# A change to a kernel

A Trainium2 kernel in Tile for eight cores. Each change is traced through the code before it is run; then its result is given, and at the end why.

## The inputs

From the reference program:

~~~python
D_MODEL = 2048
BATCH = 1
SEQ = 512
DEPTH = 1
HEAD_DIM = 128
N_Q_HEADS = 8
N_KV_HEADS = 2
Q_GROUP = N_Q_HEADS // N_KV_HEADS
ATTN_W = N_Q_HEADS * HEAD_DIM
KV_W = N_KV_HEADS * HEAD_DIM
Q_BLOCK = 128
ROPE_AXIS_DIM = HEAD_DIM // 2
ROPE_THETA = 10000.0
GRID_W = 64
CONV_W = D_MODEL // 2
CONV_K = 3
OFF_Q = 0
OFF_K = OFF_Q + ATTN_W
OFF_V = OFF_K + KV_W
OFF_CH = OFF_V + KV_W
OFF_CB = OFF_CH + CONV_W
OFF_CC = OFF_CB + CONV_W
OFF_GA = OFF_CC + CONV_W
OFF_GC = OFF_GA + D_MODEL
W_IN = OFF_GC + D_MODEL
PEER_HEADS = 8
PEER_N_KEYS = 128
PEER_N_EXPERTS = PEER_N_KEYS * PEER_N_KEYS
PEER_DK = 256
PEER_HALF = PEER_DK // 2
PEER_TOPK = 16
PEER_CHUNK = 128
PLE_DIM = 256
EPS = 1e-6
kernel_name = 'hybrid_gqa_shortconv_peer_encoder_block'
_drawn_inputs = setup_float32
def setup_float32(seed: int = 0) -> dict:
    key = jax.random.key(0)
    ks = jax.random.split(key, 20)
    f32 = jnp.float32
    nrm = lambda k, shape, s: jax.random.normal(k, shape, f32) * s
    gain = lambda k, shape: 1.0 + 0.05 * jax.random.normal(k, shape, f32)
    return {
        'x': nrm(ks[0], (BATCH, SEQ, D_MODEL), 1.0),
        'p': nrm(ks[1], (DEPTH, BATCH, SEQ, PLE_DIM), 1.0),
        'g_mix': gain(ks[2], (DEPTH, D_MODEL)),
        'w_in': nrm(ks[3], (DEPTH, D_MODEL, W_IN), D_MODEL ** -0.5),
        'g_q': gain(ks[4], (DEPTH, HEAD_DIM)),
        'g_k': gain(ks[5], (DEPTH, HEAD_DIM)),
        'conv_w': nrm(ks[6], (DEPTH, CONV_K, CONV_W), CONV_K ** -0.5),
        'w_attn_out': nrm(ks[7], (DEPTH, ATTN_W, D_MODEL), ATTN_W ** -0.5),
        'w_conv_out': nrm(ks[8], (DEPTH, CONV_W, D_MODEL), CONV_W ** -0.5),
        'w_out': nrm(ks[9], (DEPTH, D_MODEL, D_MODEL), D_MODEL ** -0.5),
        'g_ffn': gain(ks[10], (DEPTH, D_MODEL)),
        'w_peer_q': nrm(ks[11], (DEPTH, D_MODEL, PEER_HEADS * PEER_DK), D_MODEL ** -0.5),
        'peer_sub_keys': nrm(ks[12], (DEPTH, PEER_HEADS, 2, PEER_N_KEYS, PEER_HALF), PEER_HALF ** -0.5),
        'peer_u': nrm(ks[13], (DEPTH, PEER_N_EXPERTS, D_MODEL), D_MODEL ** -0.5),
        'peer_v': nrm(ks[14], (DEPTH, PEER_N_EXPERTS, D_MODEL), PEER_HEADS ** -0.5),
        'g_ple': gain(ks[15], (DEPTH, D_MODEL)),
        'w_ple': nrm(ks[16], (DEPTH, PLE_DIM, D_MODEL), PLE_DIM ** -0.5),
        'w_ple_gate': nrm(ks[17], (DEPTH, D_MODEL, D_MODEL), D_MODEL ** -0.5),
    }
def setup_float32(seed=0):
    import zlib
    import numpy as np
    out = dict(_drawn_inputs(seed))
    spreads = {}
    factors = {'g_q': 8.0, 'g_k': 7.56, 'g_ple': 6.606}
    for name, (base, spread) in spreads.items():
        noise = np.random.default_rng([zlib.crc32(name.encode()), seed]).standard_normal(out[name].shape)
        drawn = base * np.exp(spread * noise) if base else spread * noise
        out[name] = __import__('jax').numpy.asarray(drawn.astype(out[name].dtype))
    for name, factor in factors.items():
        out[name] = (out[name] * factor).astype(out[name].dtype)
    return out
def setup_inputs():
    return {k: jnp.asarray(v).astype(jnp.bfloat16) for k, v in setup_float32(0).items()}
~~~

## The kernel

This version passes the check below. Parts that the changes do not touch are left out, as marked.

~~~python
import contextlib
import numpy as np
import concourse.bass as bass
from concourse import mybir
from concourse.libnrt import PhysicalAddress
from concourse.replica_groups import get_dma_mask_from_physical, logical_to_physical_core_id
BF = mybir.dt.bfloat16
FP16 = mybir.dt.float16
F32 = mybir.dt.float32
U32 = mybir.dt.uint32
ALU = mybir.AluOpType
ACTF = mybir.ActivationFunctionType
AX = ("core_a", "core_b", "hbm")
GROUPS = [list(range(8))]
K = 1024
EPS = 1e-6
NWARM = 12
SEQ, D = 512, 2048
OFF_K, OFF_V, OFF_CH, OFF_CB, OFF_CC, OFF_GA, OFF_GC = 1024, 1280, 1536, 2560, 3584, 4608, 6656
def input_shard_spec():
    return {
        "p": (None, None, AX, None),
        "conv_w": (None, None, AX),
        "w_attn_out": (None, None, AX),
        "w_conv_out": (None, None, AX),
        "w_out": (None, AX, None),
        "w_peer_q": (None, None, AX),
        "peer_sub_keys": (None, AX, None, None, None),
        "peer_u": (None, AX, None),
        "peer_v": (None, AX, None),
    }
def _tables():
    inv = 10000.0 ** (-np.arange(0, 64, 2, dtype=np.float32) / 64.0)
    p = np.arange(128)
    row = np.stack([2 * i + p // 64 for i in range(4)], 1).astype(np.float32)
    ang = np.concatenate(
        [(row[:, :, None] * inv[None, None, :]).reshape(128, 128), (p % 64).astype(np.float32)[:, None] * inv[None, :]], 1
    )
    return np.concatenate([np.cos(ang), np.sin(ang)], axis=1).astype(np.float32)
def kernel(tc, ins, outs):
    nc = tc.nc
    out = outs[0]
    eye = np.concatenate([np.eye(128), np.tile(np.arange(128), (128, 1))], axis=1).astype(np.float16)
    eye_d = nc.inline_tensor(eye, name="eye")
    tab_d = nc.inline_tensor(_tables(), name="tables")
    tk = _tables().reshape(128, 2, 160)
    tabk_d = nc.inline_tensor(
        np.ascontiguousarray(
            np.stack(
                [np.concatenate([tk[:, :, 32 * i : 32 * i + 32], tk[:, :, 128:160]], 2).reshape(128, 128) for i in range(4)]
            )
        ),
        name="tablesk",
    )
    pid = nc.sync.partition_id()
    ktile = nc.sync.snap(pid % 4)
    ppid = nc.tensor.partition_id()
    ptok = nc.tensor.snap((ppid % 4) * 128)
    pslot = [nc.tensor.snap((ppid // 4) * 4 + i) for i in range(4)]
    kvo = nc.sync.snap((pid // 4) * 128)
    own = nc.sync.snap(pid * 128)
    own2 = nc.sync.snap(pid * 256)
    tok = nc.sync.snap(pid * 64)
    st = contextlib.ExitStack()
    with st:
        st.enter_context(tc.manual_schedule(engines={mybir.EngineType.PE, mybir.EngineType.SP}))
        mem = st.enter_context(tc.tile_pool(name="mem", bufs=1))
        psp = st.enter_context(tc.tile_pool(name="psp", bufs=8, space=bass.MemoryType.PSUM))
        def T(name, shape, dt, off):
            return mem.tile(shape, dt, name=name, offset=int(off))
        nps = [0]
        def P(dt=F32):
            nps[0] += 1
            n = 512 if dt == F32 else 1024
            return psp.tile([128, n], dt, name=f"ps{nps[0]}", tag="bank")
        B0 = 192 * K
        c16 = T("c16", [128, 256], FP16, 98 * K)
        tabs = T("tabs", [128, 320], F32, 96 * K)
        identb = T("identb", [128, 128], BF, B0)
        halfb = T("halfb", [128, 128], BF, B0 + 512)
        iota = T("iota", [128, 128], FP16, B0 + 768)
        onesb = T("onesb", [128, 128], BF, B0 + 1024)
        identf2 = T("identf2", [128, 128], F32, B0 + 1536)
        gv = T("gv", [128, 64], F32, B0 + 2048)
        keysT = T("keysT", [128, 2, 128], F32, B0 + 2304)
        xoT = T("xoT", [128, 16, 64], BF, B0 + 3328)
        x1 = T("x1", [128, 16, 64], F32, B0 + 5376)
        small = B0 + 9472
        epst = T("epst", [128, 1], F32, small + 800)
        nc.gpsimd.memset(epst[:], EPS)
        mhalf = T("mhalf", [128, 1], F32, small + 768)
        nc.gpsimd.memset(mhalf[:], -0.5)
        def rsqrt(dst, src, shape):
            nc.gpsimd.tensor_tensor(out=dst, in0=src, in1=mhalf[:].to_broadcast(shape), op=ALU.pow)
        gr = T("gr", [64, 128], BF, small)
        nc.vector.memset(gr[:], 0.0)
        warm = T("warm", [128, 1], F32, small + 928)
        nc.scalar.activation(out=warm[:], in_=epst[:], func=ACTF.Sqrt)
        xts = []
        w_in = ins["w_in"][0].rearrange("(k p) n -> p k n", p=128)
        wga = T("wga", [128, 16, 256], BF, 24 * K)
        def load_wga(ks):
            nc.sync.dma_start(out=wga[:, ks, :], in_=w_in[:, ks, bass.ds(own2 + OFF_GA, 256)])
        for i in range(4):
            if i == 3:
                load_wga(slice(0, 8))
            t = T(f"x{i}", [128, D], BF, 40 * K + 4 * K * i)
            nc.sync.dma_start(out=t[:], in_=ins["x"][0, 128 * i : 128 * (i + 1), :])
            xts.append(t)
            if i == 0:
                nc.sync.dma_start(out=c16[:], in_=eye_d[:, :])
            if i == 1:
                for k, nm in enumerate(("g_mix", "g_ffn", "g_ple")):
                    nc.sync.dma_start(out=gr[16 * k : 16 * k + 16, :], in_=ins[nm][0].rearrange("(a b) -> a b", b=128))
                nc.sync.dma_start(out=gr[50:53, :], in_=ins["conv_w"][0])
        def load_w(name, off, cols, base):
            t = T(name, [128, 16, cols], BF, base)
            nc.sync.dma_start(out=t[:], in_=w_in[:, :, bass.ds(off, cols)])
            return t
        load_wga(slice(8, 16))
        gqb = T("gqb", [128, 2, 128], BF, 101 * K)
        nc.sync.dma_start(out=gqb[:, 0, :], in_=ins["g_q"][0:1, :].to_broadcast([128, 128]))
        nc.sync.dma_start(out=gqb[:, 1, :], in_=ins["g_k"][0:1, :].to_broadcast([128, 128]))
        wkv = T("wkv", [128, 16, 256], BF, 0)
        for c, off in enumerate((kvo + OFF_K, kvo + OFF_V)):
            nc.sync.dma_start(out=wkv[:, :, 128 * c : 128 * (c + 1)], in_=w_in[:, :, bass.ds(off, 128)])
            if c == 0:
                tabk = T("tabk", [128, 128], F32, 109 * K)
                nc.sync.dma_start(out=tabk[:], in_=tabk_d[bass.ds(ktile, 1)].rearrange("a p f -> p (a f)"))
                nc.sync.dma_start(out=tabs[:], in_=tab_d[:, :])
        wq = load_w("wq", own, 128, 8 * K)
        wch = load_w("wch", own + OFF_CH, 128, 12 * K)
        wcc = load_w("wcc", own + OFF_CC, 128, 16 * K)
        wcb = load_w("wcb", own + OFF_CB, 128, 20 * K)
        nc.vector.memset(onesb[:], 1.0)
        identh = c16[:, 0:128]
        nc.gpsimd.tensor_copy(identb[:], identh)
        nc.gpsimd.tensor_copy(iota[:], c16[:, 128:256])
        wz = T("wz", [128, 512], BF, 144 * K)
        nc.gpsimd.memset(wz[:], 0.0)
        wps = P()
        for _ in range(NWARM):
            nc.tensor.matmul(wps[:], lhsT=wz[:, 0:128], rhs=wz[:], start=True, stop=True)
        gps = P(BF)
        nc.tensor.transpose(gps[:, 0:64], gr[:], identb[0:64, 0:64])
        identh2 = T("identh", [128, 128], FP16, B0 + 256)
        nc.gpsimd.tensor_copy(identh2[:], identh)
        nc.gpsimd.tensor_copy(identf2[:], identh)
        nc.gpsimd.tensor_scalar(out=halfb[:], in0=identh, scalar1=0.5, scalar2=None, op0=ALU.mult)
        gqk = T("gqk", [128, 2, 128], F32, 99 * K)
        gqs = T("gqs", [128, 2, 128], F32, 100 * K)
        nc.gpsimd.tensor_copy(gqk[:], gqb[:])
        gh = gqk[:].rearrange("p n (a h j) -> p (n a) h j", a=2, h=2)
        gsh = gqs[:].rearrange("p n (a h j) -> p (n a) h j", a=2, h=2)
        nc.gpsimd.tensor_scalar(out=gsh[:, :, 0, :], in0=gh[:, :, 1, :], scalar1=-1.0, scalar2=None, op0=ALU.mult)
        nc.gpsimd.tensor_copy(gsh[:, :, 1, :], gh[:, :, 0, :])
        ra = T("ra", [128, 4, 128], F32, 104 * K)
        rb = T("rb", [128, 4, 128], F32, 106 * K)
        rka = T("rka", [128, 1, 128], F32, 108 * K)
        rkb = T("rkb", [128, 1, 128], F32, 108 * K + 512)
        for dst, tb, g4, n, lo, nt in (
            (rka, tabk, gqk, 1, 0, 1), (rkb, tabk, gqs, 1, 64, 1), (ra, tabs, gqk, 0, 0, 4), (rb, tabs, gqs, 0, 160, 4),
        ):
            d5 = dst[:].rearrange("p i (a h j) -> p i a h j", a=2, h=2)
            g5 = g4[:, n, :].rearrange("p (a h j) -> p a h j", a=2, h=2)
            crow = tb[:, lo : lo + 32 * nt].rearrange("p (i j) -> p i j", j=32)
            ccol = tb[:, lo + 32 * nt : lo + 32 * nt + 32]
            for h in range(2):
                nc.gpsimd.tensor_tensor(
                    out=d5[:, :, 0, h, :], in0=crow, in1=g5[:, 0, h, :].unsqueeze(1).to_broadcast([128, nt, 32]),
                    op=ALU.mult,
                )
                nc.gpsimd.tensor_tensor(
                    out=d5[:, :, 1, h, :], in0=ccol.unsqueeze(1).to_broadcast([128, nt, 32]),
                    in1=g5[:, 1, h, :].unsqueeze(1).to_broadcast([128, nt, 32]), op=ALU.mult,
                )
        ssq = T("ssq", [128, 4, 2], F32, small + 256)
        rst = T("rst", [128, 4], F32, small + 288)
        hps = [P(FP16) for _ in range(8)]
        xns = [T(f"xn{i}", [128, D], FP16, 128 * K + 4 * K * i) for i in range(4)]
        def square(i):
            ca = 1152 if i == 3 else 1472
            nc.scalar.activation(out=xns[i][:, 0:ca], in_=xts[i][:, 0:ca], func=ACTF.Square, accum_out=ssq[:, i, 0:1])
            nc.vector.scalar_tensor_tensor(
                out=xns[i][:, ca:D], in0=xts[i][:, ca:D], scalar=1.0, in1=xts[i][:, ca:D], op0=ALU.mult, op1=ALU.mult,
                accum_out=ssq[:, i, 1:2],
            )
        def norm_stat(i):
            nc.vector.tensor_tensor(out=ssq[:, i, 0:1], in0=ssq[:, i, 0:1], in1=ssq[:, i, 1:2], op=ALU.add)
            nc.scalar.activation(
                out=ssq[:, i, 0:1], in_=ssq[:, i, 0:1], func=ACTF.Sqrt, scale=1.0 / D, bias=epst[:]
            )
        def norm_mult(i):
            nc.vector.reciprocal(rst[:, i : i + 1], ssq[:, i, 0:1])
            for cs in (slice(0, 1024), slice(1024, D)) if i == 3 else (slice(0, D),):
                nc.vector.tensor_scalar(
                    out=xns[i][:, cs], in0=xts[i][:, cs], scalar1=rst[:, i : i + 1], scalar2=None, op0=ALU.mult
                )
        def x_transposes(i):
            for dt in range(16):
                o = 256 * (dt % 4) + 128 * (i % 2)
                nc.tensor.transpose(
                    hps[4 * (i // 2) + dt // 4][:, o : o + 128], xns[i][:, 128 * dt : 128 * (dt + 1)], c16[:, 0:128]
                )
        hT = T("hT", [128, 16, 512], FP16, 144 * K)
        def h_evac(hf, on_act, dts=range(16)):
            for dt in dts:
                o = 256 * (dt % 4)
                src = hps[4 * hf + dt // 4][:, o : o + 256]
                dst = hT[:, dt, 256 * hf : 256 * hf + 256]
                if dt in on_act:
                    nc.scalar.activation(out=dst, in_=src, func=ACTF.Copy, scale=gv[:, dt : dt + 1])
                else:
                    nc.vector.tensor_scalar(out=dst, in0=src, scalar1=gv[:, dt : dt + 1], scalar2=None, op0=ALU.mult)
        def zhalf(ps, w, c0, hf):
            for dt in (0, 4, 1, 5, 2, 6, 3, 7, 8, 12, 9, 13, 10, 14, 11, 15):
                nc.tensor.matmul(
                    ps[:, 256 * hf : 256 * hf + 256], lhsT=w[:, dt, c0 : c0 + 128],
                    rhs=hT[:, dt, 256 * hf : 256 * hf + 256], start=(hf == 0 and dt == 0), stop=(dt == 15),
                    skip_group_check=True,
                )
        early = tc.manual_schedule(engines={mybir.EngineType.DVE, mybir.EngineType.Activation})
        early.__enter__()
        square(0)
        norm_stat(0)
        square(1)
        norm_mult(0)
        x_transposes(0)
        norm_stat(1)
        nc.vector.tensor_copy(gv[:], gps[:, 0:64])
        norm_mult(1)
        square(2)
        x_transposes(1)
        nc.vector.tensor_tensor(out=ssq[:, 2, 0:1], in0=ssq[:, 2, 0:1], in1=ssq[:, 2, 1:2], op=ALU.add)
        h_evac(0, (0,), (0, 4, 5))
        nc.scalar.activation(
            out=ssq[:, 2, 0:1], in_=ssq[:, 2, 0:1], func=ACTF.Sqrt, scale=1.0 / D, bias=epst[:]
        )
        h_evac(0, (1, 2, 3, 8, 9, 10, 11), (1, 2, 3, 6, 7, 8, 9, 10, 11, 12, 13, 14, 15))
        norm_mult(2)
        gap = [P(), P()]
        zhalf(gap[0], wga, 0, 0)
        square(3)
        norm_stat(3)
        norm_mult(3)
        zhalf(gap[1], wga, 128, 0)
        x_transposes(2)
        x_transposes(3)
        h_evac(1, (0, 1, 2, 3, 8, 9, 10, 11), (0, 4, 1, 5, 2, 6, 3, 7, 8, 12, 9, 13, 10, 14, 11, 15))
        zhalf(gap[0], wga, 0, 1)
        zhalf(gap[1], wga, 128, 1)
        early.__exit__(None, None, None)
        identh = identh2
        def zcol(w, c0=0):
            ps = P()
            for dt in range(16):
                nc.tensor.matmul(
                    ps[:], lhsT=w[:, dt, c0 : c0 + 128], rhs=hT[:, dt, :], start=(dt == 0), stop=(dt == 15)
                )
            return ps
        def gate_tanh(nm, pss, off):
            res = []
            for ct, ps in enumerate(pss):
                sg = T(f"sg{nm}{ct}", [128, 512], F32, off + 2 * K * ct)
                nc.scalar.activation(out=sg[:], in_=ps[:], func=ACTF.Tanh, scale=0.5)
                res.append(sg)
            return res
        def evac(i, dst, src):
            if i % 2 == 0:
                nc.scalar.copy(dst, src)
            else:
                nc.vector.tensor_copy(dst, src)
        u_in = ins["peer_u"][0].rearrange("(i j) d -> i j d", j=128)
        UN = [40]
        un, uT = [], []
        def load_un(e):
            t = T(f"un{e}", [128, D], BF, UN[e] * K)
            nc.sync.dma_start(out=t[:], in_=u_in[e])
            un.append(t)
        def transpose_un():
            e = len(uT)
            ut = T(f"uT{e}", [128, 16, 128], BF, 64 * K + 4 * K * e)
            for hh in range(2):
                ps = P(BF)
                for j in range(8):
                    dt = 8 * hh + j
                    nc.tensor.transpose(ps[:, 128 * j : 128 * (j + 1)], un[e][:, 128 * dt : 128 * (dt + 1)], identb[:])
                evac(0 if e else hh, ut[:, 8 * hh : 8 * hh + 8, :].rearrange("p a b -> p (a b)"), ps[:])
            uT.append(ut)
        qq = T("qq", [128, 4, 128], FP16, 116 * K)
        qkT = T("qkT", [128, 2, 512], FP16, 114 * K)
        qst = T("qst", [128, 5, 2], F32, small + 832)
        kvs = T("kvs", [128, 256], BF, 101 * K + 512)
        kva = T("kva", [128, 8, 256], BF, 160 * K)
        def norm_rope(ps, n, s0, sq, qn, t1, t2, a_tab, b_tab, dst):
            for k in range(n):
                nc.scalar.activation(
                    out=sq[:, k, :], in_=ps[:, 128 * k : 128 * k + 128], func=ACTF.Square,
                    accum_out=qst[:, s0 + k, 0:1],
                )
            nc.scalar.activation(
                out=qst[:, s0 : s0 + n, 0], in_=qst[:, s0 : s0 + n, 0], func=ACTF.Sqrt, scale=1.0 / 128.0, bias=epst[:]
            )
            nc.vector.reciprocal(qst[:, s0 : s0 + n, 1], qst[:, s0 : s0 + n, 0])
            for k in range(n):
                nc.vector.tensor_scalar(
                    out=qn[:, k, :], in0=ps[:, 128 * k : 128 * k + 128], scalar1=qst[:, s0 + k, 1:2], scalar2=None,
                    op0=ALU.mult,
                )
            nc.gpsimd.tensor_tensor(out=t1[:], in0=qn[:], in1=a_tab, op=ALU.mult)
            qnh = qn[:].rearrange("p n (a h j) -> p (n a) h j", a=2, h=2)
            t2h = t2[:].rearrange("p n (a h j) -> p (n a) h j", a=2, h=2)
            rbh = b_tab.rearrange("p n (a h j) -> p (n a) h j", a=2, h=2)
            for h in range(2):
                nc.vector.tensor_tensor(
                    out=t2h[:, :, h, :], in0=qnh[:, :, 1 - h, :], in1=rbh[:, :, h, :], op=ALU.mult
                )
            nc.vector.tensor_tensor(out=dst, in0=t1[:], in1=t2[:], op=ALU.add)
        kvp = P()
        for dt in range(16):
            nc.tensor.matmul(
                kvp[:, 0:256], lhsT=hT[:, dt, bass.ds(ptok, 128)], rhs=wkv[:, dt, :], start=(dt == 0), stop=(dt == 15)
            )
        nc.scalar.copy(kvs[:, 128:256], kvp[:, 128:256])
        norm_rope(
            kvp, 1, 4, T("ksq", [128, 1, 128], F32, 119 * K), T("kn", [128, 1, 128], F32, 119 * K + 512),
            T("kt1", [128, 1, 128], F32, 117 * K), T("kt2", [128, 1, 128], F32, 117 * K + 512), rka[:], rkb[:],
            kvs[:, 0:128].bitcast(FP16).unsqueeze(1),
        )
        with tc.collective(replica_groups=GROUPS, shared_outs=[kva[:]], sems=1) as cc:
# ... lines 331 to 347 left out
        for hh in range(2):
            ps = P()
            for k in range(2):
                i = 2 * hh + k
                for dt in range(16):
                    nc.tensor.matmul(
                        ps[:, 128 * k : 128 * k + 128], lhsT=hT[:, dt, 128 * i : 128 * (i + 1)], rhs=wq[:, dt, :],
                        start=(k == 0 and dt == 0), stop=(dt == 15), skip_group_check=True,
                    )
            norm_rope(
# ... lines 358 to 360 left out
            )
        sga = gate_tanh("a", gap, 120 * K)
        load_un(0)
        scale = float(128.0**-0.5)
        chs = T("chs", [128, 512], F32, 50 * K)
        cu = T("cu", [128, 520], F32, 172 * K)
# ... lines 367 to 372 left out
        def softmax(i):
            sp = P()
            nc.tensor.matmul(sp[:], lhsT=qkT[:, 0, 128 * i : 128 * (i + 1)], rhs=qkT[:, 1, :], start=True, stop=True)
            mx = T(f"mx{i}", [128, 4], F32, small + 320 + 32 * i)
            nc.vector.tensor_reduce(out=mx[:, 0:1], in_=sp[:], axis=mybir.AxisListType.X, op=ALU.max)
            nc.vector.tensor_scalar(out=mx[:, 1:2], in0=mx[:, 0:1], scalar1=-scale, scalar2=None, op0=ALU.mult)
            pe = T(f"pe{i}", [128, 512], FP16, 108 * K + K * i)
            nc.scalar.activation(
                out=pe[:], in_=sp[:], func=ACTF.Exp, bias=mx[:, 1:2], scale=scale, accum_out=mx[:, 2:3]
            )
            nc.vector.reciprocal(mx[:, 3:4], mx[:, 2:3])
            nc.vector.tensor_scalar(out=pe[:], in0=pe[:], scalar1=mx[:, 3:4], scalar2=None, op0=ALU.mult)
            pes.append(pe)
        def p_transpose(i):
            tp = P(FP16)
            for s in range(4):
                nc.tensor.transpose(tp[:, 128 * s : 128 * (s + 1)], pes[i][:, 128 * s : 128 * (s + 1)], identh[:])
            pT = T(f"pT{i}", [128, 4, 128], FP16, 104 * K + K * i)
            nc.vector.tensor_copy(pT[:].rearrange("p a b -> p (a b)"), tp[:, 0:512])
            return pT
        def o_part(i, pT):
            ops = P()
            for s in range(4):
                nc.tensor.matmul(ops[:, 0:128], lhsT=kva[:, bass.ds(pslot[s], 1), 128:256].rearrange("p a f -> p (a f)"), rhs=pT[:, s, :], start=(s == 0), stop=(s == 3))
            nc.scalar.copy(oT[:, 128 * i : 128 * (i + 1)], ops[:, 0:128])
        nc.scalar.copy(chs[:], zcol(wch)[:])
        for n in range(2):
            tp = P(FP16)
            for i in range(4):
                src = (
                    qq[:, i, :]
                    if n == 0
                    else kva[:, bass.ds(pslot[i], 1), 0:128].rearrange("p a f -> p (a f)").bitcast(FP16)
                )
                nc.tensor.transpose(tp[:, 128 * i : 128 * (i + 1)], src, identh[:])
            nc.vector.tensor_copy(qkT[:, n, :], tp[:, 0:512])
        ccp = P()
        for dt in range(16):
            if dt == 4:
                softmax(0)
            if dt == 8:
                softmax(1)
            nc.tensor.matmul(ccp[:], lhsT=wcc[:, dt, :], rhs=hT[:, dt, :], start=(dt == 0), stop=(dt == 15))
        softmax(2)
        softmax(3)
        nc.vector.tensor_tensor(out=cu[:, 1:513], in0=ccp[:], in1=chs[:], op=ALU.mult)
        nc.gpsimd.tensor_scalar(out=acc[:], in0=cu[:, 0:512], scalar1=gv[:, 50:51], scalar2=None, op0=ALU.mult)
        cbp = P()
        pts = []
        for dt in range(16):
            if dt in (2, 6, 10, 14):
                pts.append(p_transpose(dt // 4))
            nc.tensor.matmul(cbp[:], lhsT=wcb[:, dt, :], rhs=hT[:, dt, :], start=(dt == 0), stop=(dt == 15))
        for sc_ in (1, 2):
            nc.vector.scalar_tensor_tensor(
                out=acc[:], in0=cu[:, sc_ : sc_ + 512], scalar=gv[:, 50 + sc_ : 51 + sc_], in1=acc[:],
                op0=ALU.mult, op1=ALU.add,
            )
        for i in range(4):
            o_part(i, pts[i])
        nc.vector.tensor_tensor(out=cvT[:], in0=cbp[:], in1=acc[:], op=ALU.mult)
        cva = T("cva", [128, 8, 512], BF, 136 * K)
        oa = T("oa", [128, 8, 512], BF, 128 * K)
# ... lines 436 to 440 left out
        sgc = gate_tanh("c", [zcol(wgc, 0), zcol(wgc, 128)], 124 * K)
        nc.scalar.activation(out=warm[:], in_=sgc[1][:, 0:1], func=ACTF.Sqrt, scale=0.0, bias=epst[:])
        wpl = T("wpl", [128, 2, D], BF, 0)
        nc.gpsimd.tensor_copy(wpl[0:1, 0, 0:1], oT[0:1, 0:1])
# ... lines 445 to 447 left out
        NPE = 1
# ... lines 449 to 459 left out
        for ct in range(2):
# ... lines 461 to 466 left out
            nc.vector.scalar_tensor_tensor(
                out=t2[:], in0=sgc[ct][:], scalar=1.0, in1=yc[:], op0=ALU.add, op1=ALU.mult
            )
            mt2.append(t2)
# ... lines 471 to 475 left out
        for ct in range(2):
# ... lines 477 to 482 left out
            for h in range(2):
                t1 = T(f"mt1{ct}{h}", [128, 8, 32], F32, 108 * K + 2 * K * ct + K * h)
                m = T(f"m{ct}{h}", [128, 8, 32], BF, 116 * K + K * ct + 512 * h)
                def half(a):
                    return a.rearrange("p (s t) -> p s t", t=64)[:, :, 32 * h : 32 * h + 32]
                nc.vector.scalar_tensor_tensor(
                    out=t1[:], in0=half(sga[ct][:]), scalar=1.0, in1=half(ya[:]), op0=ALU.add, op1=ALU.mult
                )
                nc.vector.tensor_tensor(out=m[:], in0=t1[:], in1=half(mt2[ct][:]), op=ALU.add)
                mh.append(m)
            ms.append(mh)
        HG = [(h, g) for h in range(2) for g in range(2)]
# ... lines 495 to 499 left out
        def ple_product(pT2, h):
            ps = P()
            for k in range(2):
                for q in range(4):
                    nc.tensor.matmul(
                        ps[32 * q : 32 * q + 32, :], lhsT=pT2[:, k, 32 * h : 32 * h + 32],
                        rhs=wpl[:, k, 512 * q : 512 * q + 512], start=(k == 0), stop=(k == 1), skip_group_check=True,
                    )
            nc.scalar.activation(out=ple[:, h, :], in_=ps[:], func=ACTF.Copy, scale=0.5)
        def x1_sum(h, g):
            ps = P()
            gs, hs = slice(8 * g, 8 * g + 8), slice(32 * h, 32 * h + 32)
            for r in range(8):
                nc.tensor.matmul(ps[:, 0:256], lhsT=halfb[:], rhs=r2[h, g][:, r, :], start=(r == 0), stop=False)
            nc.tensor.matmul(ps[:, 0:256], lhsT=identb[:], rhs=xoT[:, gs, hs], start=False, stop=True)
            psv = ps[:, 0:256].rearrange("p (a t) -> p a t", t=32)
            nc.scalar.activation(out=sq1[:, gs, hs], in_=psv, func=ACTF.Square)
            nc.vector.tensor_tensor(
                out=x1g[:, gs, hs], in0=psv, in1=gv[:, 16 + 8 * g : 24 + 8 * g].unsqueeze(2).to_broadcast([128, 8, 32]),
                op=ALU.mult,
            )
            nc.vector.tensor_copy(x1[:, gs, hs], psv)
        ssp = [None, None]
        h2o = []
        def x1_squares(h, g):
            first = ssp[h] is None
            if first:
                ssp[h] = P()
            for dt in range(8 * g, 8 * g + 8):
                nc.tensor.matmul(
                    ssp[h][:, 0:32], lhsT=onesb[:], rhs=sq1[:, dt, 32 * h : 32 * h + 32],
                    start=(first and dt == 8 * g), stop=(not first and dt == 8 * g + 7),
                )
        def h2_own(h):
            rs1 = T(f"rs1_{h}", [128, 32], F32, small + 512 + 128 * h)
            nc.scalar.activation(out=rs1[:], in_=ssp[h][:, 0:32], func=ACTF.Sqrt, scale=1.0 / D, bias=epst[:])
            nc.vector.reciprocal(rs1[:], rs1[:])
            t = T(f"h2o_{h}", [128, 16, 32], FP16, 54 * K + K * h)
            for g in range(2):
                gs = slice(8 * g, 8 * g + 8)
                nc.vector.tensor_tensor(
                    out=t[:, gs, :], in0=x1g[:, gs, 32 * h : 32 * h + 32],
                    in1=rs1[:].unsqueeze(1).to_broadcast([128, 8, 32]), op=ALU.mult,
                )
            h2o.append(t)
        def x1_sum_dve(h, g):
            gs, hs = slice(8 * g, 8 * g + 8), slice(32 * h, 32 * h + 32)
            f4 = T(f"e4_{h}{g}", [128, 4, 256], F32, 104 * K)
            f2 = T(f"e2_{h}{g}", [128, 2, 256], F32, 108 * K)
            f1 = T(f"e1_{h}{g}", [128, 256], F32, 110 * K)
            r = r2[h, g]
            nc.vector.tensor_tensor(out=f4[:], in0=r[:, 0:4, :], in1=r[:, 4:8, :], op=ALU.add)
            nc.vector.tensor_tensor(out=f2[:], in0=f4[:, 0:2, :], in1=f4[:, 2:4, :], op=ALU.add)
            nc.vector.tensor_tensor(out=f1[:], in0=f2[:, 0, :], in1=f2[:, 1, :], op=ALU.add)
            nc.vector.scalar_tensor_tensor(
                out=x1[:, gs, hs], in0=f1[:].rearrange("p (a t) -> p a t", t=32), scalar=0.5, in1=xoT[:, gs, hs],
                op0=ALU.mult, op1=ALU.add,
            )
            nc.vector.tensor_tensor(
                out=x1g[:, gs, hs], in0=x1[:, gs, hs],
                in1=gv[:, 16 + 8 * g : 24 + 8 * g].unsqueeze(2).to_broadcast([128, 8, 32]), op=ALU.mult,
            )
        def w_out_part(h, g, js):
            for j in js:
                dt = 8 * g + j
                ps = P()
                for ct in range(2):
                    nc.tensor.matmul(
                        ps[:, 0:256], lhsT=wo[:, ct, 128 * dt : 128 * (dt + 1)],
                        rhs=ms[ct][h][:].rearrange("p s t -> p (s t)"), start=(ct == 0), stop=(ct == 1),
                    )
                evac(1 if j % 4 == 3 and (h, g) != (1, 1) else 0, s2[h, g][:, :, j, :], ps[:, 0:256].rearrange("p (s t) -> p s t", t=32))
        pool_order = tc.manual_schedule(engines={mybir.EngineType.Pool, mybir.EngineType.DVE, mybir.EngineType.Activation})
        pool_order.__enter__()
        with tc.collective(replica_groups=GROUPS, shared_outs=[r2[k][:] for k in HG], sems=4) as cc:
            def w_out_send(h, g):
                sem = cc.sems[2 * h + g]
                inc = cc.remote_dma_broadcast_einops(
                    r2[h, g][:], s2[h, g][:].rearrange("p s a t -> p s (a t)"), remote_sem=sem,
                    rearrange="R p S f -> S p R f",
                )
                cc.wait_inc(sem, inc, acquire=[r2[h, g][:]])
# ... lines 582 to 588 left out
        x1_sum(0, 1)
        nc.scalar.activation(out=sq1[:, 0:8, 0:32], in_=x1[:, 0:8, 0:32], func=ACTF.Square)
        ple_product(pT2, 1)
        x1_squares(0, 1)
# ... lines 593 to 599 left out
        h2_own(1)
        h2 = {(h, g): T(f"h2_{h}{g}", [128, 8, 256], FP16, 144 * K + 4 * K * (2 * h + g)) for h, g in HG}
        with tc.collective(replica_groups=GROUPS, shared_outs=[h2[k][:] for k in HG], sems=4, stream="h2") as cc:
            for h, g in HG:
# ... lines 604 to 607 left out
                cc.wait_inc(cc.sems[2 * h + g], inc, acquire=[h2[h, g][:]])
        pool_order.__exit__(None, None, None)
        while len(uT) < NPE:
            transpose_un()
        def h2k(dt, h):
            return h2[h, dt // 8][:, :, 32 * (dt % 8) : 32 * (dt % 8) + 32]
# ... lines 614 to 619 left out
        for h, g in HG:
            for a in range(2):
                for dt in range(8 * g, 8 * g + 8):
                    nc.tensor.matmul(
                        pqp[a][:, 256 * h : 256 * h + 256], lhsT=wpq[:, dt, 128 * a : 128 * (a + 1)], rhs=h2k(dt, h),
                        start=(h == 0 and dt == 0), stop=(dt == 15), skip_group_check=True,
                    )
        for a in range(2):
            evac(a, pqs[:, a, :], pqp[a][:])
        hid = []
        def u_tile():
            e = len(hid)
            hd = T(f"hid{e}", [128, 512], BF, 176 * K + K * e)
            ps = P()
            for h in range(2):
                for dt in range(16):
                    nc.tensor.matmul(
                        ps[:, 256 * h : 256 * h + 256], lhsT=uT[e][:, dt, :], rhs=h2k(dt, h),
                        start=(h == 0 and dt == 0), stop=(dt == 15), skip_group_check=True,
                    )
            nc.scalar.activation(out=hd[:], in_=ps[:], func=ACTF.Gelu)
            hid.append(hd)
        u_tile()
        sc = T("sc", [128, 4, 2, 128], F32, 160 * K)
        sc2 = T("sc2", [128, 4, 2, 128], F32, 164 * K)
        for i in range(4):
            ps = P()
            for a in range(2):
                nc.tensor.matmul(
                    ps[:, 128 * a : 128 * (a + 1)], lhsT=pqs[:, a, 128 * i : 128 * (i + 1)], rhs=keysT[:, a, :],
                    start=(a == 0), stop=True, skip_group_check=True,
                )
            nc.scalar.copy(sc[:, i, :, :].rearrange("p a b -> p (a b)"), ps[:, 0:256])
        for e in range(1, 4):
            u_tile()
        iota8 = T("iota8", [128, 128, 8], FP16, 76 * K)
        nc.gpsimd.tensor_copy(iota8[:], iota[:].unsqueeze(2).to_broadcast([128, 128, 8]))
        for e in range(4, 7):
            u_tile()
        NEG = -3.0e38
# ... lines 660 to 674 left out
        for i in range(4):
            nc.vector.tensor_tensor(
                out=cand[:, i, :].rearrange("p (a b) -> p a b", b=16),
                in0=sv[:, i, 0, :].unsqueeze(2).to_broadcast([128, 16, 16]),
                in1=sv[:, i, 1, :].unsqueeze(1).to_broadcast([128, 16, 16]), op=ALU.add,
            )
            nc.vector.max(tv[:, i, 0:8], cand[:, i, :])
# ... lines 682 to 684 left out
            nc.vector.max_index(tp[:, i, 8:16], tv[:, i, 8:16], cand2[:, i, :])
        pk = T("pk", [128, 4, 3, 16], FP16, 170 * K)
        tau = T("tau", [128, 2, 4, 16], U32, 170 * K + 512)
        taf = T("taf", [128, 2, 4, 16], F32, 171 * K)
        nc.vector.tensor_scalar(out=tau[:, 0], in0=tp[:], scalar1=4, scalar2=None, op0=ALU.logical_shift_right)
        nc.vector.tensor_scalar(out=tau[:, 1], in0=tp[:], scalar1=15, scalar2=None, op0=ALU.bitwise_and)
        nc.vector.tensor_copy(taf[:].rearrange("p a b c -> p (a b c)"), tau[:].rearrange("p a b c -> p (a b c)"))
        eq = T("eq", [128, 4, 16, 16], F32, 136 * K)
        for a in range(2):
# ... lines 694 to 698 left out
            nc.vector.tensor_tensor(
                out=eq[:], in0=eq[:], in1=sif[:, :, a, :].unsqueeze(2).to_broadcast([128, 4, 16, 16]), op=ALU.mult
            )
            with nc.allow_low_precision("integers below 128 are exact in fp16"):
                nc.vector.tensor_reduce(out=pk[:, :, a, :], in_=eq[:], axis=mybir.AxisListType.X, op=ALU.add)
        ex = T("ex", [128, 4, 16], F32, 171 * K + 512)
        es = T("es", [128, 8], F32, 171 * K + 768)
        nc.vector.tensor_tensor(
            out=ex[:], in0=tv[:], in1=tv[:, :, 0:1].to_broadcast([128, 4, 16]), op=ALU.subtract
        )
        nc.scalar.activation(out=ex[:], in_=ex[:], func=ACTF.Exp)
        nc.vector.tensor_reduce(out=es[:, 0:4], in_=ex[:], axis=mybir.AxisListType.X, op=ALU.add)
        nc.vector.reciprocal(es[:, 4:8], es[:, 0:4])
        nc.vector.tensor_tensor(
            out=pk[:, :, 2, :], in0=ex[:], in1=es[:, 4:8].unsqueeze(2).to_broadcast([128, 4, 16]), op=ALU.mult
        )
        kp = P(FP16)
        for i in range(4):
            nc.tensor.transpose(
                kp[0:48, 128 * i : 128 * (i + 1)], pk[:, i].rearrange("p a b -> p (a b)"), identh[:]
            )
        pkT = T("pkT", [48, 512], FP16, small + 1024)
        nc.vector.tensor_copy(
            pkT[:].rearrange("p (s h t) -> p h s t", s=8, h=2), kp[0:48, 0:512].rearrange("p (h s t) -> p h s t", s=8, h=2)
        )
        dpool = st.enter_context(tc.tile_pool(name="dpk", bufs=1, space=bass.MemoryType.DRAM))
        pkd = dpool.tile([3, 8, 16, 64], FP16, name="pkd")
        it = T("it", [128, 3, 64], FP16, small + 2048)
        mark = T("mark", [1, 16], FP16, small + 960)
        nc.vector.tensor_copy(mark[:], pk[0:1, 0, 0, :])
        with tc.collective(replica_groups=GROUPS, shared_outs=[pkd[:], mark[:]], sems=1) as cc:
# ... lines 730 to 736 left out
        for b in range(4):
# ... lines 738 to 741 left out
            vt.append(t)
        gsn = T("gsn", [128, 128, 64], FP16, 128 * K)
        def g_chunk(c):
            b = c % 3
            ts = slice(8 * c, 8 * c + 8)
            p1 = T(f"p1_{c}", [128, 128, 8], FP16, 64 * K + 4 * K * b)
            p2 = T(f"p2_{c}", [128, 128, 8], FP16, 66 * K + 4 * K * b)
# ... lines 749 to 794 left out
        VG = [[(0, 4), (4, 4), (8, 4), (12, 4)], [(0, 4), (4, 4), (8, 4), (12, 2), (14, 2)]]
# ... lines 796 to 886 left out
        def x2_transposes(h, xp, ks):
            for k in ks:
                nc.tensor.transpose(
                    xp[:, 128 * k : 128 * k + 128], x2[h][:, k].rearrange("p q t -> p (q t)"), identf2[:]
                )
            nc.scalar.copy(xnf[h][:, 128 * ks[0] : 128 * ks[-1] + 128], xp[:, 128 * ks[0] : 128 * ks[-1] + 128])
# ... lines 893 to 918 left out
        def store_half(h):
            w = 512 // NC7[h]
            with tc.If(pid == 0):
                for c in range(NC7[h]):
                    for q in range(4):
                        nc.sync.dma_start(
                            out=ov[h, q][:, :, w * c : w * c + w], in_=fa[h][c][32 * q : 32 * q + 32, :, :]
                        )
        def e6(h, gs):
            return tc.collective(replica_groups=GROUPS, shared_outs=[r6[h][g][:] for g in gs], sems=len(gs))
# ... lines 929 to 966 left out
~~~

## The check

Each version is built for the chip and then run in the instruction-level simulator with its race detector on. The run must end, and the outputs must be finite and agree with the reference within bounds. A version can fail by a data race, a semaphore race, a deadlock, NaN or inf, wrong values, a read of memory that it has not written, or a refusal by the build. The simulator fills memory that was never written with NaN and refuses most reads of bytes that still belong to an earlier tile. Tile gives a tile its slot at its first write; tiles of one tag take their slots in the order in which the code first writes them, while other ready work may be reordered; a deadlock over slots is found when the kernel is built. The race detector takes semaphore waits and drains, with what follows from them, as order. Queue order serves between TensorE's matmuls and transposes, except in the row-tile case below; on another engine it does not order a compute instruction's write after an earlier compute instruction's read, whatever the distance. It also counts as data races, when nothing orders them, two engines on one PSUM bank and 32-partition quadrant, reads included; two matmuls from different row tiles of one tiling mode into one bank and quadrant; and two Pool instructions in which different Q7 cores both read or both write the same 16 partitions, the cores being counted from each operand's start partition. A wait on an engine's compute instruction covers its earlier compute instructions. Most reads of SBUF or PSUM bytes last written under another tensor's name are refused, padding included.

## Change 1, to the kernel above

~~~diff
--- before.py
+++ after.py
@@ -14,7 +14,9 @@
 GROUPS = [list(range(8))]
 K = 1024
 EPS = 1e-6
-NWARM = 12
+NWARM = 8
+RS_UP = 32.0
+ACT_PAIRS = (0, 2, 4, 7)
 SEQ, D = 512, 2048
 OFF_K, OFF_V, OFF_CH, OFF_CB, OFF_CC, OFF_GA, OFF_GC = 1024, 1280, 1536, 2560, 3584, 4608, 6656
 def input_shard_spec():
@@ -102,8 +104,10 @@
         def load_wga(ks):
             nc.sync.dma_start(out=wga[:, ks, :], in_=w_in[:, ks, bass.ds(own2 + OFF_GA, 256)])
         for i in range(4):
+            if i == 2:
+                load_wga(slice(0, 8))
             if i == 3:
-                load_wga(slice(0, 8))
+                load_wga(slice(8, 12))
             t = T(f"x{i}", [128, D], BF, 40 * K + 4 * K * i)
             nc.sync.dma_start(out=t[:], in_=ins["x"][0, 128 * i : 128 * (i + 1), :])
             xts.append(t)
@@ -113,11 +117,11 @@
                 for k, nm in enumerate(("g_mix", "g_ffn", "g_ple")):
                     nc.sync.dma_start(out=gr[16 * k : 16 * k + 16, :], in_=ins[nm][0].rearrange("(a b) -> a b", b=128))
                 nc.sync.dma_start(out=gr[50:53, :], in_=ins["conv_w"][0])
+        load_wga(slice(12, 16))
         def load_w(name, off, cols, base):
             t = T(name, [128, 16, cols], BF, base)
             nc.sync.dma_start(out=t[:], in_=w_in[:, :, bass.ds(off, cols)])
             return t
-        load_wga(slice(8, 16))
         gqb = T("gqb", [128, 2, 128], BF, 101 * K)
         nc.sync.dma_start(out=gqb[:, 0, :], in_=ins["g_q"][0:1, :].to_broadcast([128, 128]))
         nc.sync.dma_start(out=gqb[:, 1, :], in_=ins["g_k"][0:1, :].to_broadcast([128, 128]))
@@ -176,79 +180,89 @@
                 )
         ssq = T("ssq", [128, 4, 2], F32, small + 256)
         rst = T("rst", [128, 4], F32, small + 288)
-        hps = [P(FP16) for _ in range(8)]
+        hb = [P() for _ in range(6)]
         xns = [T(f"xn{i}", [128, D], FP16, 128 * K + 4 * K * i) for i in range(4)]
+        dg = [T(f"dg{i}", [128, 128], FP16, 160 * K + 256 * i) for i in range(4)]
         def square(i):
-            ca = 1152 if i == 3 else 1472
+            ca = (1120, 1120, 1024, 1024)[i]
             nc.scalar.activation(out=xns[i][:, 0:ca], in_=xts[i][:, 0:ca], func=ACTF.Square, accum_out=ssq[:, i, 0:1])
             nc.vector.scalar_tensor_tensor(
                 out=xns[i][:, ca:D], in0=xts[i][:, ca:D], scalar=1.0, in1=xts[i][:, ca:D], op0=ALU.mult, op1=ALU.mult,
                 accum_out=ssq[:, i, 1:2],
             )
-        def norm_stat(i):
-            nc.vector.tensor_tensor(out=ssq[:, i, 0:1], in0=ssq[:, i, 0:1], in1=ssq[:, i, 1:2], op=ALU.add)
+            nc.vector.tensor_scalar(
+                out=ssq[:, i, 1:2], in0=ssq[:, i, 1:2], scalar1=1.0 / D, scalar2=EPS, op0=ALU.mult, op1=ALU.add
+            )
             nc.scalar.activation(
-                out=ssq[:, i, 0:1], in_=ssq[:, i, 0:1], func=ACTF.Sqrt, scale=1.0 / D, bias=epst[:]
-            )
-        def norm_mult(i):
-            nc.vector.reciprocal(rst[:, i : i + 1], ssq[:, i, 0:1])
-            for cs in (slice(0, 1024), slice(1024, D)) if i == 3 else (slice(0, D),):
-                nc.vector.tensor_scalar(
-                    out=xns[i][:, cs], in0=xts[i][:, cs], scalar1=rst[:, i : i + 1], scalar2=None, op0=ALU.mult
-                )
-        def x_transposes(i):
-            for dt in range(16):
-                o = 256 * (dt % 4) + 128 * (i % 2)
-                nc.tensor.transpose(
-                    hps[4 * (i // 2) + dt // 4][:, o : o + 128], xns[i][:, 128 * dt : 128 * (dt + 1)], c16[:, 0:128]
-                )
+                out=rst[:, i : i + 1], in_=ssq[:, i, 0:1], func=ACTF.Sqrt, scale=1.0 / D, bias=ssq[:, i, 1:2]
+            )
+        def diag(i):
+            nc.vector.reciprocal(rst[:, i : i + 1], rst[:, i : i + 1])
+            nc.vector.tensor_scalar(
+                out=dg[i][:], in0=c16[:, 0:128], scalar1=RS_UP, scalar2=rst[:, i : i + 1], op0=ALU.mult, op1=ALU.mult
+            )
+        def x_transposes(i, pairs):
+            for p in pairs:
+                for k in range(2):
+                    dt = 2 * p + k
+                    nc.tensor.matmul(
+                        hb[p % 6][:, 256 * k + 128 * (i % 2) : 256 * k + 128 * (i % 2) + 128],
+                        lhsT=xts[i][:, 128 * dt : 128 * (dt + 1)], rhs=dg[i][:],
+                        start=(i % 2 == 0 and k == 0), stop=True, skip_group_check=True,
+                    )
         hT = T("hT", [128, 16, 512], FP16, 144 * K)
-        def h_evac(hf, on_act, dts=range(16)):
+        def h_evac(hf, pairs):
+            for p in pairs:
+                for k in range(2):
+                    dt = 2 * p + k
+                    src = hb[p % 6][:, 256 * k : 256 * k + 256]
+                    dst = hT[:, dt, 256 * hf : 256 * hf + 256]
+                    if p in ACT_PAIRS:
+                        nc.scalar.activation(out=dst, in_=src, func=ACTF.Copy, scale=gv[:, dt : dt + 1])
+                    else:
+                        nc.vector.tensor_scalar(out=dst, in0=src, scalar1=gv[:, dt : dt + 1], scalar2=None, op0=ALU.mult)
+        zn = [0]
+        def zhalf(hf, dts):
             for dt in dts:
-                o = 256 * (dt % 4)
-                src = hps[4 * hf + dt // 4][:, o : o + 256]
-                dst = hT[:, dt, 256 * hf : 256 * hf + 256]
-                if dt in on_act:
-                    nc.scalar.activation(out=dst, in_=src, func=ACTF.Copy, scale=gv[:, dt : dt + 1])
-                else:
-                    nc.vector.tensor_scalar(out=dst, in0=src, scalar1=gv[:, dt : dt + 1], scalar2=None, op0=ALU.mult)
-        def zhalf(ps, w, c0, hf):
-            for dt in (0, 4, 1, 5, 2, 6, 3, 7, 8, 12, 9, 13, 10, 14, 11, 15):
-                nc.tensor.matmul(
-                    ps[:, 256 * hf : 256 * hf + 256], lhsT=w[:, dt, c0 : c0 + 128],
-                    rhs=hT[:, dt, 256 * hf : 256 * hf + 256], start=(hf == 0 and dt == 0), stop=(dt == 15),
-                    skip_group_check=True,
-                )
+                for c in range(2):
+                    nc.tensor.matmul(
+                        gap[c][:, 256 * hf : 256 * hf + 256], lhsT=wga[:, dt, 128 * c : 128 * c + 128],
+                        rhs=hT[:, dt, 256 * hf : 256 * hf + 256], start=(zn[0] == 0), stop=(zn[0] % 16 == 15),
+                        skip_group_check=True,
+                    )
+                zn[0] += 1
         early = tc.manual_schedule(engines={mybir.EngineType.DVE, mybir.EngineType.Activation})
         early.__enter__()
+        A, B = range(6), range(6, 8)
         square(0)
-        norm_stat(0)
+        diag(0)
+        x_transposes(0, A)
         square(1)
-        norm_mult(0)
-        x_transposes(0)
-        norm_stat(1)
-        nc.vector.tensor_copy(gv[:], gps[:, 0:64])
-        norm_mult(1)
+        nc.vector.tensor_copy(gv[:, 16:64], gps[:, 16:64])
+        nc.vector.tensor_scalar(out=gv[:, 0:16], in0=gps[:, 0:16], scalar1=1.0 / RS_UP, scalar2=None, op0=ALU.mult)
+        gap = [P(), P()]
+        diag(1)
+        x_transposes(1, A)
+        h_evac(0, (0, 1))
+        x_transposes(0, B)
+        x_transposes(1, B)
+        h_evac(0, (2, 3, 4, 5))
         square(2)
-        x_transposes(1)
-        nc.vector.tensor_tensor(out=ssq[:, 2, 0:1], in0=ssq[:, 2, 0:1], in1=ssq[:, 2, 1:2], op=ALU.add)
-        h_evac(0, (0,), (0, 4, 5))
-        nc.scalar.activation(
-            out=ssq[:, 2, 0:1], in_=ssq[:, 2, 0:1], func=ACTF.Sqrt, scale=1.0 / D, bias=epst[:]
-        )
-        h_evac(0, (1, 2, 3, 8, 9, 10, 11), (1, 2, 3, 6, 7, 8, 9, 10, 11, 12, 13, 14, 15))
-        norm_mult(2)
-        gap = [P(), P()]
-        zhalf(gap[0], wga, 0, 0)
+        h_evac(0, B)
+        diag(2)
+        zhalf(0, (2, 0, 3, 1, 6, 4, 7, 5))
+        zhalf(0, (10, 8, 11, 9))
+        x_transposes(2, (2, 3, 4, 5))
+        zhalf(0, (12, 14, 13, 15))
+        x_transposes(2, (0, 1))
         square(3)
-        norm_stat(3)
-        norm_mult(3)
-        zhalf(gap[1], wga, 128, 0)
-        x_transposes(2)
-        x_transposes(3)
-        h_evac(1, (0, 1, 2, 3, 8, 9, 10, 11), (0, 4, 1, 5, 2, 6, 3, 7, 8, 12, 9, 13, 10, 14, 11, 15))
-        zhalf(gap[0], wga, 0, 1)
-        zhalf(gap[1], wga, 128, 1)
+        diag(3)
+        x_transposes(3, A)
+        h_evac(1, (0, 1))
+        x_transposes(2, B)
+        x_transposes(3, B)
+        h_evac(1, (2, 3, 4, 5, 6, 7))
+        zhalf(1, (2, 0, 3, 1, 6, 4, 7, 5, 10, 8, 11, 9, 12, 14, 13, 15))
         early.__exit__(None, None, None)
         identh = identh2
         def zcol(w, c0=0):
~~~

### Trace

1. The hunks, in order.
 - Constants: `NWARM` 12 to 8; new `RS_UP = 32.0` and `ACT_PAIRS = (0, 2, 4, 7)`.
 - Loads: `wga` arrives as slices 0:8 (at i == 2), 8:12 (at i == 3) and 12:16 (after the x loop), all on SP.
 - PSUM: eight FP16 `hps` become six F32 `hb`, tag "bank", `bufs=8`.
 - SBUF: four new `dg` tiles [128,128] FP16 at 160K + 256*i.
 - `square` absorbs the statistic. `diag` builds 32*rstd on a diagonal. `x_transposes` becomes a matmul of `xts` against `dg`.
 - `h_evac` goes by pairs. `zhalf` fills both `gap` banks and counts with `zn`. The order of calls is rewritten, and `gv[:, 0:16]` is divided by 32.

2. Loads. Slices 0:8, 8:12 and 12:16 cover all 16 k values once. `wga` is 16*256*2 = 8 KiB, at 24K to 32K; x tiles lie at 40K to 56K. `load_wga` is defined before the loop. Every `zhalf` lhsT range is therefore loaded.

3. Slots. Are there enough banks? First writes run: `wps` 1, `gps` 2, `hb[0]`..`hb[5]` 3 to 8 in `x_transposes(0, A)`, then `gap[0]` and `gap[1]`. The last two need two slots back. `wps` is touched only by warm-up matmuls. `gps` is last read by the two `gv` writes on DVE, which stand before the first `zhalf` and depend on nothing from `gap`. Both can be released, so nothing circles. `kvp` and later tiles take `hb` banks after `h_evac(1, ...)`, whose inputs come earlier.

4. Bits in `hb`. `start=(i % 2 == 0 and k == 0)`. For p = 0: i=0, k=0 clears the bank's bits and writes columns 0:128; k=1 writes 256:384 where bits are clear, so it overwrites. i=1 writes 128:256 and 384:512, also clear. The Trainium skill's PSUM page states that a matmul without `first_mm` overwrites where the bit is clear; only the first matmul in the bank carries the flag, and the columns are disjoint.
 For p = 6, `hb[6 % 6]` is `hb[0]`: i=0, k=0 starts again, clearing the old bits, and the other three overwrite. In half 1, i=2 starts each bank, and i=3 follows for the same pair before evacuation. For p = 7 in `hb[1]` the sequence is the same. No group is mixed with another.

5. Does pair 6 overwrite pair 0 before it is read? In half 0 the order is `x_transposes(0, A)`, `x_transposes(1, A)`, `h_evac(0, (0, 1))`, `x_transposes(0, B)`. The evacuation reads the same tile `hb[0]`, so Tile puts a wait before the PE write.
 Half 1: `x_transposes(2, (2, 3, 4, 5))` follows `h_evac(0, (2, 3, 4, 5))`, and `x_transposes(2, (0, 1))` follows `h_evac(0, B)`. `x_transposes(2, B)` follows `h_evac(1, (0, 1))`. Each bank holds one pair at a time.
 Two readers of one bank: `hb[0]` is read by ACT for p = 0 and by DVE for p = 6, with a PE write between that waits on the first and is awaited by the second. `hb[1]` swaps DVE then ACT in the same way. Within one pair both k reads are on one engine. No bank conflict remains.

6. `zhalf` accumulation. `zn` is 0 on the first trip, and both c matmuls see `start=True`, each in its own bank. Half 0 calls have 8 + 4 + 4 = 16 entries, covering dt 0..15 once. At trip 16, hf=1 writes columns 256:512 with no start; the bits there are clear since the bank's start, so the first value overwrites and 15 more add. Stops fall at 15 and 31. The final dt list also has all 16.

7. Arithmetic. `out[m, n]` is the sum over k of x[k, m]*dg[k, n], that is x[n, m]*32*rstd[n]: the transposed, normalised block. `h_evac` multiplies by g_mix/32, which gives h.
 `square` makes ssq1/D + EPS on DVE; ACT takes sqrt(ssq0/D + that), the right RMS with epsilon once. `diag` inverts it. Columns 16:64 of `gv` keep their values, and printed later uses (16.., 50..) lie there. FP16 rounding of `dg` is about 2^-11, as the old fp16 `xns` had.

8. Operands. BF lhsT with FP16 rhs already occurs in `wga` against `hT`. `tensor_scalar` with an immediate and an F32 [128,1] pointer fits the vector engine's scalar operands. Bias `ssq[:, i, 1:2]` is F32 [128,1]. `h_evac` reads F32 PSUM and writes FP16 SBUF. Start partitions are all 0. The PSUM output is F32, 128 columns inside a bank. Nothing here is illegal.

9. First writers and order across engines. `dg` is fully written by DVE before PE reads it; `c16` comes by DMA. `ssq` columns 0 and 1 are written by ACT and DVE accumulators before use. `rst` is written by ACT and inverted by DVE. `xns` now only receives squares and is read by no printed line; its two column ranges are disjoint.
 Does a manual order cross? ACT: square 0, sqrt 0, square 1, sqrt 1, evacuations, square 2, sqrt 2, p 7, square 3. DVE: square 0, diag 0, square 1, gv, diag 1, evacuations, square 2, p 6, diag 2. Each dependence points to an earlier line, so no cycle appears.

10. `dg` against its neighbours. `hT` is 16*512*2 = 16 KiB, 144K to exactly 160K. `dg` fills 160K to 161K, so they do not touch. `kva` occupies 160K to 164K and is written by peers. Could a peer write over `dg` while PE reads it? The collective names `shared_outs=[kva[:]]`, and `kva` overlaps the released `dg`, so readiness has to wait for its readers. Lines 331 to 347, which send, are left out. The same pattern stands in `h2`, a shared output over the old `hT`. Locally, `kvp` also needs all of `hT`, hence every `dg` read.

11. Longer life of `xts`. PE now reads x0..x3 until `x_transposes(3, B)`. `un0` at 40K and `chs` at 50K come later and wait on those releases; PE does not depend on either to reach that point. The removed `norm_mult` reads leave no later user without a wait.

12. Removed names. `norm_stat`, `norm_mult` and `hps` have no printed use left. `gap` is bound before the first `zhalf` call. `identh` still becomes `identh2` after the early block.

13. Weighing. No printed line gives a fault. The riskiest new access is the PE read of `dg` inside bytes that peers later write as `kva`; `shared_outs=[kva[:]]` closes it. Next is reuse of `hb[0]` and `hb[1]` by pairs 6 and 7, closed by the intervening `h_evac` and the fresh `start`. The forecast is a pass.

Verdict before the run: it passes the check (chance of passing: 87 in 100).

### Result

The version passed the check.

## Why change 1 passed

A near version deadlocked:

~~~text
concourse.bass_interp.DeadlockException: Deadlock detected!
Tile hT_222 (needed by I-261, InstActivation from kernel.py::221) is waiting for a slot of tag 'offset=147456 bytes=16384 bufs=1 align_bytes=32' of pool 'mem' (bufs=1); live tiles on the bytes of that tag's free slots: dg0_218, dg1_219.
If tiles on the same bytes must be live at the same time, give one of them other bytes, for example with offset= or a larger ring window.
Core 0, ins I-262, InstActivation from kernel.py::221 deadlocked waiting for instruction I-261, InstActivation from kernel.py::221 to start in instruction I-262
[cut]
~~~

From that version to this one:

~~~diff
--- before.py
+++ after.py
@@ -182,7 +182,6 @@
         rst = T("rst", [128, 4], F32, small + 288)
         hb = [P() for _ in range(6)]
-        gap = [P(), P()]
         xns = [T(f"xn{i}", [128, D], FP16, 128 * K + 4 * K * i) for i in range(4)]
-        dg = [T(f"dg{i}", [128, 128], FP16, 145 * K + 256 * i - 1024) for i in range(4)]
+        dg = [T(f"dg{i}", [128, 128], FP16, 160 * K + 256 * i) for i in range(4)]
         def square(i):
             ca = (1120, 1120, 1024, 1024)[i]
@@ -199,6 +198,7 @@
             )
         def diag(i):
+            nc.vector.reciprocal(rst[:, i : i + 1], rst[:, i : i + 1])
             nc.vector.tensor_scalar(
-                out=dg[i][:], in0=c16[:, 0:128], scalar1=RS_UP, scalar2=rst[:, i : i + 1], op0=ALU.mult, op1=ALU.divide
+                out=dg[i][:], in0=c16[:, 0:128], scalar1=RS_UP, scalar2=rst[:, i : i + 1], op0=ALU.mult, op1=ALU.mult
             )
         def x_transposes(i, pairs):
@@ -241,4 +241,5 @@
         nc.vector.tensor_copy(gv[:, 16:64], gps[:, 16:64])
         nc.vector.tensor_scalar(out=gv[:, 0:16], in0=gps[:, 0:16], scalar1=1.0 / RS_UP, scalar2=None, op0=ALU.mult)
+        gap = [P(), P()]
         diag(1)
         x_transposes(1, A)
~~~

The place that could most easily break is where `dg` lies relative to `hT`. `hT` is 16*512*2 = 16 KiB at `144 * K`, so it ends at 160K. The line `dg = [T(f"dg{i}", [128, 128], FP16, 160 * K + 256 * i) for i in range(4)]` starts exactly there.

The near version wrote `145 * K + 256 * i - 1024`, which is 144K + 256*i: all four `dg` tiles lay inside `hT`. The message names `hT_222` at offset=147456 (144K), with live tiles `dg0_218` and `dg1_219`.

The cycle follows from the printed order. `h_evac(0, (0, 1))` makes the first write of `hT`, the Activation I-261. It needs `dg0` and `dg1` released. Their last readers are `x_transposes(0, B)` and `x_transposes(1, B)`. Pair 6 of `x_transposes(0, B)` writes `hb[0]`, which must first be read by that same evacuation. I-262 only queues behind I-261.

At 160K the evacuation no longer waits for the release of `dg`. The deciding rule comes from the message: tiles live at the same time need different bytes. The other two differences, in `diag` and in the position of `gap`, do not appear in the message; no run with either of them alone is shown.

On a chip. No chip run of this version is shown, and a pass in the simulator leaves that open.

The trace in hindsight. The forecast was right. Step 10 holds the deciding fact: `hT` ends at 160K and `dg` fills 160K to 161K, "so they do not touch". It did not follow what an overlap would do, although step 5 lists the order that makes the cycle, and step 13 ranked `kva` as the riskiest access.

Step 10's claim that `kva` readiness waits for the `dg` readers leaned on `shared_outs=[kva[:]]`; the sending lines are left out. The pass settles, in the simulator, that doubt and the doubts on reuse of `hb[0]` and `hb[1]`, and, in the build, the doubt on the slots for `gap`.

To carry over. When a change adds a tile at a fixed offset, compute its byte range against each tile first written after the new tile's first write and before its last read. If they overlap, check whether that last read depends on the other tile's first writer.
